# A change to a kernel

A Trainium2 kernel in raw Bass. Each change is traced through the code before it is run; then its result is given, and at the end why.

## The inputs

From the reference program:

~~~python
D_MODEL = 1024
BATCH = 1
SEQ = 512
DEPTH = 2
CONV_CH = D_MODEL // 2
CONV_WIDTH = 31
SGU_CH = D_MODEL // 2
SGU_GROUPS = 8
SGU_GROUP_CH = SGU_CH // SGU_GROUPS
SGU_CHUNK = 128
EVEN_IN = 2 * CONV_CH + 2 * SGU_CH
ATTN_GROUPS = ((128, 1), (512, 4), (2048, 16))
N_ATTN_GROUPS = len(ATTN_GROUPS)
HEADS_PER_GROUP = 8
HEAD_DIM = 128
ATTN_WIDTH = HEADS_PER_GROUP * HEAD_DIM
ODD_IN = N_ATTN_GROUPS * 3 * ATTN_WIDTH
ATTN_BLOCK = 128
ROT_DIM = HEAD_DIM // 4
ROPE_THETA = 500000.0
FFN_HIDDEN = ((-(-8 * D_MODEL // 3) + 255) // 256) * 256
N_EVEN = (DEPTH + 1) // 2
N_ODD = DEPTH // 2
DN_ALPHA = (2.0 * DEPTH) ** 0.25
DN_BETA = (8.0 * DEPTH) ** -0.25
LN_EPS = 1e-5
kernel_name = 'hybrid_conv_sgu_dilated_attn_deepnorm'
_drawn_inputs = setup_inputs
def setup_inputs(seed: int = 0) -> dict:
    key = jax.random.key(seed)
    ks = jax.random.split(key, 20)
    f32 = jnp.float32
    def nrm(k, shape, scale):
        return jax.random.normal(k, shape, f32) * scale
    x = jax.random.normal(ks[0], (BATCH, SEQ, D_MODEL), f32)
    positions = jnp.broadcast_to(jnp.arange(SEQ, dtype=jnp.int32), (BATCH, SEQ))
    ev_w_in = nrm(ks[1], (N_EVEN, D_MODEL, EVEN_IN), D_MODEL ** -0.5)
    ev_conv_w = nrm(ks[2], (N_EVEN, CONV_WIDTH, CONV_CH), CONV_WIDTH ** -0.5)
    ev_conv_b = nrm(ks[3], (N_EVEN, CONV_CH), 0.02)
    ev_conv_ln_g = 1.0 + nrm(ks[4], (N_EVEN, CONV_CH), 0.05)
    ev_conv_ln_b = nrm(ks[5], (N_EVEN, CONV_CH), 0.02)
    ev_sgu_ln_g = 1.0 + nrm(ks[6], (N_EVEN, SGU_CH), 0.05)
    ev_sgu_ln_b = nrm(ks[7], (N_EVEN, SGU_CH), 0.02)
    ev_w_spatial = nrm(ks[8], (N_EVEN, SGU_GROUPS, SGU_CHUNK, SGU_CHUNK), SGU_CHUNK ** -0.5)
    ev_b_spatial = 1.0 + nrm(ks[9], (N_EVEN, SGU_GROUPS, SGU_CHUNK), 0.1)
    ev_w_out = nrm(ks[10], (N_EVEN, CONV_CH + SGU_CH, D_MODEL), DN_BETA * (CONV_CH + SGU_CH) ** -0.5)
    od_w_qkv = nrm(ks[11], (N_ODD, D_MODEL, ODD_IN), D_MODEL ** -0.5)
    od_w_out = nrm(ks[12], (N_ODD, ATTN_WIDTH, D_MODEL), DN_BETA * ATTN_WIDTH ** -0.5)
    ffn_w_gate = nrm(ks[13], (DEPTH, D_MODEL, FFN_HIDDEN), D_MODEL ** -0.5)
    ffn_w_up = nrm(ks[14], (DEPTH, D_MODEL, FFN_HIDDEN), D_MODEL ** -0.5)
    ffn_w_down = nrm(ks[15], (DEPTH, FFN_HIDDEN, D_MODEL), DN_BETA * FFN_HIDDEN ** -0.5)
    ln_g = 1.0 + nrm(ks[16], (DEPTH, 2, D_MODEL), 0.05)
    ln_b = nrm(ks[17], (DEPTH, 2, D_MODEL), 0.02)
    return {'x': x, 'positions': positions,
            'ev_w_in': ev_w_in, 'ev_conv_w': ev_conv_w, 'ev_conv_b': ev_conv_b,
            'ev_conv_ln_g': ev_conv_ln_g, 'ev_conv_ln_b': ev_conv_ln_b,
            'ev_sgu_ln_g': ev_sgu_ln_g, 'ev_sgu_ln_b': ev_sgu_ln_b,
            'ev_w_spatial': ev_w_spatial, 'ev_b_spatial': ev_b_spatial, 'ev_w_out': ev_w_out,
            'od_w_qkv': od_w_qkv, 'od_w_out': od_w_out,
            'ffn_w_gate': ffn_w_gate, 'ffn_w_up': ffn_w_up, 'ffn_w_down': ffn_w_down,
            'ln_g': ln_g, 'ln_b': ln_b}
def setup_inputs(seed=0):
    import zlib
    import numpy as np
    out = dict(_drawn_inputs(seed))
    spreads = {}
    factors = {'ev_conv_b': 8.0,
     'ev_conv_ln_g': 6.241,
     'ev_conv_ln_b': 25.919,
     'ev_sgu_ln_g': 8.0,
     'ev_sgu_ln_b': 43.976,
     'ev_b_spatial': 3.469}
    for name, (base, spread) in spreads.items():
        noise = np.random.default_rng([zlib.crc32(name.encode()), seed]).standard_normal(out[name].shape)
        drawn = base * np.exp(spread * noise) if base else spread * noise
        out[name] = __import__('jax').numpy.asarray(drawn.astype(out[name].dtype))
    for name, factor in factors.items():
        out[name] = (out[name] * factor).astype(out[name].dtype)
    return out
~~~

## The kernel

This version passes the check below. Parts that the changes do not touch are left out, as marked.

~~~python
from contextlib import ExitStack
import numpy as np
import concourse.bass as bass
from concourse import mybir
F32 = mybir.dt.float32
F32R = mybir.dt.float32r
I32 = mybir.dt.int32
ACT = mybir.ActivationFunctionType
ALU = mybir.AluOpType
AXX = mybir.AxisListType.X
P = 128
D_MODEL = 1024
SEQ = 512
TILES = SEQ // P
KD = D_MODEL // P
CONV_CH = D_MODEL // 2
CONV_WIDTH = 31
PAD = CONV_WIDTH - 1
CC = CONV_CH // P
SGU_GROUPS = 8
GROUP_CH = CONV_CH // SGU_GROUPS
HEADS = 8
DH = 128
ROT = DH // 4
ROPE_THETA = 500000.0
NG = 3
DIL = 4
# ... lines 28 to 53 left out
C_MASK, C_L, C_LT, C_R, C_UT, C_FREQ, C_SIGN = 0, 512, 1024, 1536, 1540, 1668, 1669
# ... lines 55 to 77 left out
    half = ROT // 2
# ... lines 79 to 82 left out
def trunk(nc, x, positions, ev_w_in, ev_conv_w, ev_conv_b, ev_conv_ln_g, ev_conv_ln_b, ev_sgu_ln_g,
# ... lines 84 to 86 left out
    with ctx:
        def sb(name, shape, dt=F32, scope=ctx):
            return scope.enter_context(nc.sbuf_tensor(name, shape, dt))
        def sem(name):
            return ctx.enter_context(nc.semaphore(name))
        x_res = sb("x_res", [P, TILES, D_MODEL])
        xt_hi = sb("xt_hi", [P, KD, SEQ], F32R)
        xt_lo = sb("xt_lo", [P, KD, SEQ], F32R)
# ... lines 95 to 97 left out
        ident = sb("ident", [P, P])
        ones = sb("ones", [P, P])
# ... lines 100 to 105 left out
        mean_var = sb("mean_var", [P, TILES, 2])
# ... lines 107 to 109 left out
        shift = sb("shift", [P, TILES])
        std = sb("std", [P, TILES])
        rstd = sb("rstd", [P, TILES])
        eps = sb("eps", [P, 1])
        pq = ctx.enter_context(nc.psum_tensor("pq", [P, 4, 512], F32))
        ps = [pq[:, j, :] for j in range(4)]
        ps += [ctx.enter_context(nc.psum_tensor(f"ps{j}", [P, 512], F32)) for j in range(4, 8)]
        with ExitStack() as s:
            mix_hi = sb("mix_hi", [P, KD, SEQ], F32R, s)
            mix_lo = sb("mix_lo", [P, KD, SEQ], F32R, s)
            a_pad = sb("a_pad", [P, CC, PAD + SEQ], F32, s)
            acc = sb("acc", [P, CC, SEQ], F32, s)
            u_t = sb("u_t", [P, CC, SEQ], F32, s)
            v_tok = sb("v_tok", [P, TILES, CONV_CH], F32, s)
# ... lines 124 to 135 stand in the diff
            hidden = sb("hidden", [P, 1, SEQ], F32, s)
            rot_tmp = hidden[:, 0, :].rearrange("p (n t) -> p n t", n=4)
            pos_i = ones[:, :].bitcast(I32)
        with ExitStack() as s:
            ot_hi = sb("ot_hi", [P, QUAD, SEQ], F32R, s)
            ot_lo = sb("ot_lo", [P, QUAD, SEQ], F32R, s)
            probs = [sb(f"probs{j}", [P, BLOCKS * P], F32, s) for j in range(QUAD)]
            probs_t = sb("probs_t", [P, BLOCKS * P], F32, s)
            v_att = sb("v_att", [P, NG, TILES, QUAD * DH], F32, s)
            qk = sb("qk", [P, 2, 2, SEQ], F32, s)
            o_sum = sb("o_sum", [P, 2, SEQ], F32, s)
            rot = norm_g[:, :].rearrange("p (c t) -> p c t", c=2)
            cos_s, sin_s = norm_b[0:ROT, 0:SEQ], norm_b[0:ROT, SEQ:2 * SEQ]
# ... lines 149 to 163 left out
        w_used = sem("w_used")
# ... lines 165 to 168 left out
        par_loaded = sem("par_loaded")
        sgu_loaded = sem("sgu_loaded")
# ... lines 171 to 173 left out
        ones_set = sem("ones_set")
        pad_set = sem("pad_set")
        dve_link = sem("dve_link")
        par_turned = sem("par_turned")
        par_set = sem("par_set")
        wsp_turned = sem("wsp_turned")
        wsp_set = sem("wsp_set")
        xt_turned = sem("xt_turned")
        xt_hi_set = sem("xt_hi_set")
        xt_set = sem("xt_set")
        sig_set = sem("sig_set")
        a_set = sem("a_set")
        acc_set = sem("acc_set")
        v_in = sem("v_in")
# ... lines 188 to 193 stand in the diff
        g_set = sem("g_set")
        mixhi_set = sem("mixhi_set")
        mixlo_set = sem("mixlo_set")
        mean_done = sem("mean_done")
        xc_set = sem("xc_set")
        sq_set = sem("sq_set")
# ... lines 200 to 213 left out
        sum_begun = sem("sum_begun")
        tap_product = sem("tap_product")
        tap_added = sem("tap_added")
# ... lines 217 to 237 left out
        pt_done = sem("pt_done")
        pt_act = sem("pt_act")
        pt_dve = sem("pt_dve")
        o_done = sem("o_done")
        near_copied = sem("near_copied")
        o_set = sem("o_set")
# ... lines 244 to 253 stand in the diff
        def qk_slab(s, c=0):
            h, g = divmod(s, NG)
            return S_ATT + h // QUAD * TURN_SLABS + 2 * (h % QUAD * NG + g) + c
        def v_slab(turn, k):
            return S_ATT + turn * TURN_SLABS + QK_SLABS + k
        def scored(s):
# ... lines 260 to 269 left out
        def head_rows(head):
            return (ot_hi, ot_lo, head) if head < QUAD else (xt_hi, xt_lo, head - QUAD)
        def quarter(q):
            return q * 512, min(512, BLOCKS * P - q * 512)
        class Link:
            def __init__(self, eng, which):
                self.eng, self.sem, self.n = eng, which, 0
            def mark(self, ins):
                ins.then_inc(self.sem, 1)
                self.n = self.n + 1
                return self.n
            def wait(self, value=None):
                self.eng.wait_ge(self.sem, self.n if value is None else value)
# ... lines 283 to 317 left out
        def _(sp):
            def load_view(slab, turns, view):
                slot = slab % RING
                if slab >= RING:
                    sp.wait_ge(w_lo_ready, slab - RING + 1 + RING * turns)
                dst = w_stage[slot][:, :].rearrange("p (k n) -> p k n", k=view.shape[1])
                sp.dma_start(dst, view).then_inc(w_loaded[slot], 16)
            def load(slab):
                load_view(slab, 0, slab_view(slab))
            def load_ln(e, layer, which):
                if e:
                    sp.wait_ge(x_normed, 2 * SHIFT_TILES * e)
                    sp.wait_ge(x_normed_end, 2 * e)
                if e == 2:
                    sp.wait_ge(qk_set, HEADS * NG)
                for dst, src in ((norm_g, ln_g), (norm_b, ln_b)):
                    sp.dma_start(dst[:, :], src[layer, which:which + 1, :].partition_broadcast(P)
                                 ).then_inc(ln_loaded[e], 16)
            sp.dma_start(ident[:, :], ident_in).then_inc(ident_loaded, 16)
            for i in range(TILES):
                sp.dma_start(x_res[:, i, :], x[0, i * P:(i + 1) * P, :]).then_inc(x_loaded[i], 16)
                if i == 1:
                    load(0)
            for slab in range(1, RING):
# ... lines 342 to 353 stand in the diff
                             ev_b_spatial[0, h:h + 1, :].partition_broadcast(GROUP_CH)).then_inc(sgu_loaded, 16)
            load_ln(0, 0, 0)
            for slab in range(RING, S_UP0):
                load(slab)
            def load_up(first, layer):
                gate_up = [w[layer].rearrange("(k p) (s n) -> p k s n", p=P, n=P) for w in (ffn_w_gate, ffn_w_up)]
                with sp.Fori(0, N_UP // RING) as t:
                    for j in range(RING):
                        load_view(first + j, t, gate_up[j % 2][:, :, 2 * t + j // 2, :])
            def load_down(first, layer, e):
# ... lines 364 to 367 left out
                with sp.Fori(0, (N_DOWN - 2) // RING) as t:
# ... lines 369 to 371 left out
            for q in range(TILES):
                sp.dma_start(pos_i[q * ROT:(q + 1) * ROT], positions[:, q * P:(q + 1) * P].partition_broadcast(ROT)
# ... lines 374 to 382 left out
            for i in range(TILES):
                if i < 2:
                    sp.wait_ge(x_normed, 2 * (3 * SHIFT_TILES + i + 1))
                else:
                    sp.wait_ge(x_normed_end, 2 * (3 + i - 1))
                sp.dma_start(out[0, i * P:(i + 1) * P, :], x_res[:, i, :]).then_inc(out_stored, 16)
            sp.wait_ge(out_stored, 16 * TILES)
        @block.gpsimd
        def _(pool):
            pool.memset(ones[:, :], 1.0 / CONV_CH).then_inc(ones_set, 1)
            pool.memset(eps[:, :], EPS).then_inc(ones_set, 1)
            pool.memset(a_pad[:, :, 0:PAD], 0.0).then_inc(pad_set, 1)
            def split_low(slab, turns=0):
                pool.wait_ge(w_hi_ready, slab + 1 + RING * turns)
                pool.tensor_tensor(w_lo[slab % RING][:, :], w_stage[slab % RING][:, :],
                                   w_hi[slab % RING][:, :].bitcast(F32), ALU.subtract).then_inc(w_lo_ready, 1)
            def add_shift(e, i):
                for half in range(2):
                    xh = x_res[:, i, half * 512:(half + 1) * 512]
                    pool.wait_ge(x_gained, 2 * (e * SHIFT_TILES + i) + half + 1)
                    pool.tensor_tensor(xh, xh, norm_b[:, half * 512:(half + 1) * 512], ALU.add).then_inc(x_normed, 1)
# ... lines 404 to 413 left out
            for slab in range(S_UP0):
                split_low(slab)
                for n, c, w in conv_taps(slab):
                    if w == dve_taps[c]:
                        pool.wait_ge(sum_begun, c + 1)
                    pool.wait_ge(tap_product, n + 1)
                    if n:
                        pool.wait_ge(tap_added, n)
                    pool.tensor_tensor(acc[:, c, :], acc[:, c, :], mixed[:, n % 2, :], ALU.add).then_inc(tap_added, 1)
# ... lines 423 to 442 left out
        def _(pe):
            def slab_ready(slab, turns=0):
                pe.wait_ge(w_lo_ready, slab + 1 + RING * turns)
            def columns(slab, bank, tiles=(0, TILES)):
                hi, lo = (w[slab % RING][:, :].rearrange("p (k n) -> p k n", n=P) for w in (w_hi, w_lo))
                at = slice(tiles[0] * P, tiles[1] * P)
                for k in range(KD):
                    pe.matmul(ps[bank][:, at], hi[:, k, :], xt_hi[:, k, at], start=(k == 0), stop=False)
                    pe.matmul(ps[bank][:, at], hi[:, k, :], xt_lo[:, k, at], start=False, stop=False)
                    last = pe.matmul(ps[bank][:, at], lo[:, k, :], xt_hi[:, k, at], start=False, stop=(k == KD - 1))
                return last
            def columns_behind_norm(first, banks, e, turn=True, turns=0):
# ... lines 455 to 462 left out
                for j, bank in enumerate(banks):
                    columns(first + j, bank, (2, TILES)).then_inc(w_used, 1)
            def tokens(slab, base, width, bank, t_hi, t_lo, tile, first, end):
                hi, lo = (w[slab % RING][:, base:base + width] for w in (w_hi, w_lo))
                o = ps[bank][:, 0:width]
                pe.matmul(o, t_hi[:, tile * P:(tile + 1) * P], hi, start=first, stop=False)
                pe.matmul(o, t_hi[:, tile * P:(tile + 1) * P], lo, start=False, stop=False)
                return pe.matmul(o, t_lo[:, tile * P:(tile + 1) * P], hi, start=False, stop=end)
            def turn_x(e, i):
                for half in range(2):
# ... lines 473 to 475 left out
                    elif e:
                        pe.wait_ge(x_normed_end, 2 * (e - 1) + half + 1)
                    for c in range(4):
                        col = (4 * half + c) * P
                        last = pe.transpose(bank[:, c * P:(c + 1) * P], x_res[:, i, col:col + P], ident[:, :])
                    last.then_inc(xt_turned, 1)
            pe.wait_ge(ident_loaded, 16)
            for i in range(TILES):
                pe.wait_ge(x_loaded[i], 16)
                turn_x(0, i)
            pe.wait_ge(xt_set, 4)
# ... lines 487 to 504 stand in the diff
                if c >= 2:
                    pe.wait_ge(a_set, c - 1)
                for j in range(2):
                    slab_ready(slab + j)
# ... lines 509 to 522 stand in the diff
                last.then_inc(w_used, 1)
# ... lines 524 to 539 stand in the diff
                        half = (h % 2) * GROUP_CH
                        last = pe.matmul(ps[4 + pair][half:half + GROUP_CH, n * P:(n + 1) * P],
                                         v_tok[:, n, h * GROUP_CH:(h + 1) * GROUP_CH], wsp_t[:, h, :],
# ... lines 543 to 550 stand in the diff
                    slab_ready(slab)
                    if half == 0:
                        pe.wait_ge(mixlo_set, 2 * s + 2)
                    for i in range(TILES):
                        for k in range(2):
                            row = CC + 2 * s + k
                            last = tokens(slab, 512 * k, 512, i + 4 * half, mix_hi[:, row, :], mix_lo[:, row, :],
                                          i, s == 0 and k == 0, False)
                        if half == 0 and s == 0 and i == 1:
                            pe.wait_ge(xc_set, CC)
                            spatial(CC - 1)
                        if half == 0 and s == 1 and i == 1:
                            pe.wait_ge(sq_sum_set, 1)
                            pe.matmul(ps[4][:, :], ones[:, :], acc[:, 0, :], start=True, stop=True
                                      ).then_inc(var_done, 1)
                    last.then_inc(w_used, 1)
            def both_halves(slab, t_hi, t_lo, row, i, first, end):
                for half in range(2):
                    last = tokens(slab, 512 * half, 512, i + 4 * half, t_hi[:, row, :], t_lo[:, row, :], i, first, end)
                return last
            def whole_rows(slab, t_hi, t_lo, row, order=range(TILES), first=False, banks_read=None):
# ... lines 572 to 576 left out
                last.then_inc(w_used, 1)
            pe.wait_ge(u_set, CC)
# ... lines 579 to 581 left out
            def finish_tiles(e, slab, t_hi, t_lo, row):
                for j in range(3):
                    slab_ready(slab + j)
                for i in range(TILES):
                    for j in range(3):
                        last = both_halves(slab + j, t_hi, t_lo, row + j, i, False, j == 2)
                        if i == TILES - 1:
                            last.then_inc(w_used, 1)
# ... lines 590 to 595 left out
            for k in range(CC):
                pe.wait_ge(mixlo_set, CC + k + 1)
# ... lines 598 to 600 left out
            def feed_forward(layer, up, down, e):
                done = layer * KF
                def product(slab, t, bank):
                    slab_ready(slab, t)
                    columns(slab, bank).then_inc(w_used, 1)
# ... lines 606 to 634 left out
            def scores(s):
                h, g = divmod(s, NG)
                q, key = qk[:, s % 2, 0, :], qk[:, s % 2, 1, :]
# ... lines 638 to 776 left out
        def _(act):
            def split_high(slab, turns=0):
                act.wait_ge(w_loaded[slab % RING], 16 * (slab // RING + 1) + 16 * turns)
                if slab >= RING:
                    act.wait_ge(w_used, slab - RING + 1 + RING * turns)
                act.activation(w_hi[slab % RING][:, :], w_stage[slab % RING][:, :], ACT.Copy).then_inc(w_hi_ready, 1)
# ... lines 783 to 788 left out
            def norm(e, following):
                def root(i):
# ... lines 791 to 796 left out
                    act.activation(std[:, i:i + 1], sq_sum[:, i:i + 1], ACT.Sqrt, bias=eps[:, 0:1],
                                   scale=1.0 / D_MODEL).then_inc(ln_std, 1)
                def scale(i):
                    act.wait_ge(ln_scale, e * SHIFT_TILES + i + 1)
                    act.activation(x_res[:, i, :], x_res[:, i, :], ACT.Identity, bias=shift[:, i:i + 1],
                                   scale=rstd[:, i:i + 1]).then_inc(x_scaled, 1)
# ... lines 803 to 829 left out
            act.wait_ge(ones_set, 2)
# ... lines 831 to 836 left out
            for slab in range(1, RING):
                split_high(slab)
            def multiply_taps(slab):
                for n, c, w in conv_taps(slab):
                    if w == dve_taps[c]:
                        act.wait_ge(a_set, c + 1)
                    if n >= 2:
                        act.wait_ge(tap_added, n - 1)
                    at = c * CONV_WIDTH + w
                    act.activation(mixed[:, n % 2, :], a_pad[:, c, w:w + SEQ], ACT.Copy, scale=par[:, at:at + 1]
                                   ).then_inc(tap_product, 1)
            def split_and_taps(slab):
                split_high(slab)
                multiply_taps(slab)
            for c in range(CC):
                act.wait_ge(w_used, S_IN + 2 * c + 2)
                if c >= 2:
                    act.wait_ge(a_set, c - 1)
# ... lines 855 to 861 stand in the diff
            split_and_taps(12)
            split_and_taps(13)
            split_high(14)
            for i in range(TILES):
                if i < TILES - 1:
# ... lines 867 to 882 stand in the diff
                if c == 1:
                    for cc in range(CC):
                        act.wait_ge(xc_set, cc + 1)
                        act.activation(acc[:, cc, :], a_pad[:, cc, 0:SEQ], ACT.Square).then_inc(sq_set, 1)
# ... lines 887 to 893 stand in the diff
                    act.wait_ge(mixlo_set, CC + c - 1)
                act.activation(mixed[:, c % 2, :], a_pad[:, c, 0:SEQ], ACT.Silu, scale=par[:, gain + c:gain + c + 1],
                               bias=par[:, offset + c:offset + c + 1]).then_inc(silu_set, 1)
                act.wait_ge(silu_set, c + 1)
                act.activation(mix_hi[:, c, :], mixed[:, c % 2, :], ACT.Copy).then_inc(mixhi_set, 1)
                if c < 3:
                    split_high(21 + c)
            norm(0, S_UP0)
            def rotary_tables():
                for n, table in enumerate((sin_t, cos_t)):
# ... lines 904 to 907 left out
            def feed_forward(layer, up, down, e):
                done = layer * KF
                def chunk(t, j):
                    n = done + 2 * t + j
                    act.wait_ge(w_used, up + 4 * t + 2 * j + 1)
# ... lines 913 to 917 left out
                    act.activation(ht_hi[:, bass.ds(2 * t + j, 1), :], hidden[:, :, :], ACT.Copy).then_inc(hthi_set, 1)
# ... lines 919 to 933 left out
            def copy_qk(s):
                g = s % NG
                act.wait_ge(w_used, qk_slab(s) + 2)
                if s >= 2:
                    act.wait_ge(*scored(s - 2))
                for c in range(2):
                    src = ps[2 * (s % 2) + c][:, :]
                    dst = qk[:, s % 2, c, :]
                    if g:
                        src = src.rearrange("p (m r) -> p r m", r=DIL)
# ... lines 944 to 957 left out
            def copy_turned(h, q, bank):
                start, width = quarter(q)
                act.wait_ge(pt_done, 4 * h + q + 1)
                act.activation(turned_probs(h)[:, start:start + width], ps[bank][:, 0:width], ACT.Copy).then_inc(pt_act, 1)
            def copy_near(h, bank):
# ... lines 963 to 965 left out
                act.activation(o_sum[:, h % 2, :], ps[bank][:, :], ACT.Copy).then_inc(near_copied, 1)
            def o_high(h):
                t_hi, _, row = head_rows(h)
                act.wait_ge(o_set, h + 1)
                act.activation(t_hi[:, row, :], o_sum[:, h % 2, :], ACT.Copy).then_inc(othi_set, 1)
# ... lines 971 to 1028 left out
        def _(dve):
            link = Link(dve, dve_link)
            def x_low(e, i):
                for half in range(2):
# ... lines 1033 to 1035 left out
                    dve.tensor_tensor(xt_lo[:, 4 * half:4 * half + 4, i * P:(i + 1) * P],
                                      ps[i + 4 * half][:, :].rearrange("p (c n) -> p c n", n=P), hi.bitcast(F32),
                                      ALU.subtract).then_inc(xt_set, 1)
            def norm_in(e, i):
                if i < TILES - 1:
                    dve.wait_ge(acc_done, e * (TILES - 1) + i + 1)
                else:
                    dve.wait_ge(w_used, (S_UP0, S_ATT, S_UP1, N_SLABS)[e])
# ... lines 1044 to 1047 left out
                link.wait()
                dve.tensor_scalar(neg_mean[:, i:i + 1], row_sum[:, i, 0:1], row_sum[:, i, 1:2], -1.0 / D_MODEL,
                                  ALU.add, ALU.mult).then_inc(row_summed, 1)
            def norm_scale(e, i):
                dve.wait_ge(ln_std, e * TILES + i + 1)
                link.mark(dve.reciprocal(rstd[:, i:i + 1], std[:, i:i + 1]))
                link.wait()
                dve.tensor_tensor(shift[:, i:i + 1], neg_mean[:, i:i + 1], rstd[:, i:i + 1], ALU.mult
                                  ).then_inc(ln_scale, 1)
            def norm_gain(e, i):
# ... lines 1058 to 1060 left out
                for half in range(2):
                    xh, cols = x_res[:, i, half * 512:(half + 1) * 512], slice(half * 512, (half + 1) * 512)
                    dve.tensor_tensor(xh, xh, norm_g[:, cols], ALU.mult).then_inc(x_gained, 1)
# ... lines 1064 to 1069 left out
            def norm_short_end(e, i):
                dve.wait_ge(ln_std, e * TILES + i + 1)
                link.mark(dve.reciprocal(rstd[:, i:i + 1], std[:, i:i + 1]))
                link.wait()
                for cols in (slice(0, 512), slice(512, D_MODEL)):
                    dve.scalar_tensor_tensor(out=x_res[:, i, cols], in0=x_res[:, i, cols], scalar=rstd[:, i:i + 1],
                                             in1=norm_b[:, cols], op0=ALU.mult, op1=ALU.add).then_inc(x_normed_end, 1)
# ... lines 1077 to 1108 left out
                x_low(0, i)
            def gate_in(c):
                dve.wait_ge(sig_set, c + 1)
                dve.tensor_tensor(a_pad[:, c, PAD:PAD + SEQ], ps[2 * (c % 2)][:, :], sig[:, c % 2, :], ALU.mult
                                  ).then_inc(a_set, 1)
            self_tap = {}
            def taps(*steps):
# ... lines 1116 to 1132 stand in the diff
            dve.wait_ge(wsp_loaded, 16)
            for half in range(2):
                if half == 0:
                    dve.wait_ge(cst_loaded, 16)
                dve.wait_ge(wsp_turned, half + 1)
                dve.tensor_tensor(wsp_t[:, 4 * half:4 * half + 4, :],
                                  ps[5 + half][:, :].rearrange("p (h n) -> p h n", n=P),
# ... lines 1140 to 1182 stand in the diff
                dve.wait_ge(u_set, c + 1)
# ... lines 1184 to 1192 stand in the diff
                dve.wait_ge(mixhi_set, c + 1)
                dve.tensor_tensor(mix_lo[:, CC + c, :], mixed[:, c % 2, :], mix_hi[:, CC + c, :].bitcast(F32),
                                  ALU.subtract).then_inc(mixlo_set, 1)
            gated(0)
            gated(1)
            gated_low(0)
            gated_low(1)
            dve.wait_ge(mean_done, 1)
            for c in range(CC):
                dve.tensor_tensor(a_pad[:, c, 0:SEQ], acc[:, c, :], ps[7][:, :], ALU.subtract).then_inc(xc_set, 1)
            gated(2)
            gated(3)
            gated_low(2)
            gated_low(3)
            dve.wait_ge(sq_set, CC)
            link.mark(dve.tensor_tensor(acc[:, 2, :], acc[:, 2, :], acc[:, 3, :], ALU.add))
            link.mark(dve.tensor_tensor(acc[:, 0, :], acc[:, 0, :], acc[:, 1, :], ALU.add))
            link.wait()
            dve.tensor_tensor(acc[:, 0, :], acc[:, 0, :], acc[:, 2, :], ALU.add).then_inc(sq_sum_set, 1)
            dve.wait_ge(std_set, 1)
            link.mark(dve.reciprocal(sig[:, 0, :], sig[:, 0, :]))
            link.wait()
            dve.wait_ge(sq_set, CC)
            for c in range(CC):
                dve.tensor_tensor(a_pad[:, c, 0:SEQ], a_pad[:, c, 0:SEQ], sig[:, 0, :], ALU.mult).then_inc(y_set, 1)
            for c in range(CC):
                dve.wait_ge(mixhi_set, CC + c + 1)
                dve.tensor_tensor(mix_lo[:, c, :], mixed[:, c % 2, :], mix_hi[:, c, :].bitcast(F32), ALU.subtract
                                  ).then_inc(mixlo_set, 1)
            norm(0)
            def rotary_angles():
# ... lines 1224 to 1226 left out
                def turns_of(src, scale, phase):
                    link.mark(dve.tensor_scalar(k, src, scale, phase, ALU.mult, ALU.add))
                    link.wait()
                    link.mark(dve.tensor_scalar(k, k, ROUND_MAGIC, None, ALU.add))
                    link.wait()
                    link.mark(dve.tensor_scalar(k, k, -ROUND_MAGIC, None, ALU.add))
                    link.wait()
                def take(dst, src, part):
                    link.mark(dve.scalar_tensor_tensor(out=dst, in0=k, scalar=-part, in1=src, op0=ALU.mult, op1=ALU.add))
                    link.wait()
                link.mark(dve.tensor_copy(ang, pos_i))
                link.wait()
                link.mark(dve.tensor_scalar(ang, ang, cst[:, C_FREQ:C_FREQ + 1], None, ALU.mult))
                link.wait()
# ... lines 1241 to 1244 left out
                link.wait()
# ... lines 1246 to 1249 left out
                link.wait()
                for n, phase in enumerate((0.0, 0.25)):
# ... lines 1252 to 1257 left out
                    link.wait()
# ... lines 1259 to 1261 left out
                link.wait()
            def feed_forward(layer, e):
                done = layer * KF
                with dve.Fori(0, N_UP // RING) as t:
                    for j in range(2):
                        n = done + 2 * t + j
                        dve.wait_ge(gate_set, n + 1)
                        dve.wait_ge(w_used, (S_UP1 if layer else S_UP0) + 4 * t + 2 * j + 2)
# ... lines 1270 to 1286 left out
            def rotate(s):
                g = s % NG
                dve.wait_ge(qk_copied, s + 1)
                src = pq[0:ROT, 2 * (s % 2):2 * (s % 2) + 2, :]
# ... lines 1291 to 1300 left out
                if g:
                    src = src.rearrange("p c (m r) -> p c r m", r=DIL)
# ... lines 1303 to 1310 left out
            def maxima(h, far):
                st = st_far if far else st_near
                hq = h % QUAD
                pair = cst[:, C_MASK + 2 * P:C_MASK + 4 * P] if not far else cst[:, C_MASK:C_MASK + 2 * P]
                pair = pair.unsqueeze(1).broadcast_to([P, 2, 2 * P])
# ... lines 1316 to 1336 left out
            def merge(turn):
# ... lines 1338 to 1361 left out
                for h in range(QUAD):
                    ins = dve.tensor_tensor(fac_sel[:, :, h, :],
# ... lines 1364 to 1370 left out
            def weigh(h):
                hq = h % QUAD
                for i in range(TILES):
# ... lines 1374 to 1376 left out
                    ins = dve.tensor_scalar(far, far, fac_far[:, hq, i:i + 1], None, ALU.mult)
# ... lines 1378 to 1443 left out
~~~

## The check

Each version is built for the chip and then run in the instruction-level simulator with its race detector on. The run must end, and the outputs must be finite and agree with the reference within bounds. A version can fail by a data race, a semaphore race, a deadlock, NaN or inf, wrong values, a read of memory that it has not written, or a refusal by the build. The simulator fills memory that was never written with NaN and refuses most reads of bytes that still belong to an earlier tile.

## Change 1, to the kernel above

~~~diff
--- before.py
+++ after.py
@@ -124,12 +124,10 @@
             wsp_raw = sb("wsp_raw", [P, SGU_GROUPS, P], F32, s)
             wsp_t = sb("wsp_t", [P, SGU_GROUPS, P], F32, s)
             b_sp = sb("b_sp", [P, CC, P], F32, s)
-            sgu_g = sb("sgu_g", [P, CONV_CH], F32, s)
-            sgu_b = sb("sgu_b", [P, CONV_CH], F32, s)
             sig = sb("sig", [P, 2, SEQ], F32, s)
             mixed = sb("mixed", [P, 2, SEQ], F32, s)
             par_rows = sb("par_rows", [P, 512 + P], F32, s)
-            par = sb("par", [P, CC * CONV_WIDTH + 12], F32, s)
+            par = sb("par", [P, CC * CONV_WIDTH + 5 * CC], F32, s)
         with ExitStack() as s:
             ht_hi = sb("ht_hi", [P, KF, SEQ], F32R, s)
             ht_lo = sb("ht_lo", [P, KF, SEQ], F32R, s)
@@ -188,6 +186,9 @@
         v_gelu = sem("v_gelu")
         v_var = sem("v_var")
         v_std = sem("v_std")
+        v_scale = sem("v_scale")
+        offset_summed = sem("offset_summed")
+        offset_set = sem("offset_set")
         v_set = sem("v_set")
         u_set = sem("u_set")
         sv_done = sem("sv_done")
@@ -244,10 +245,13 @@
         othi_set = sem("othi_set")
         ot_set = sem("ot_set")
         block = ctx.enter_context(nc.Block())
-        dve_taps = (8, 22)
+        dve_taps = (10, 26)
         pool_taps = [(c, w) for c in range(2) for w in range(dve_taps[c], CONV_WIDTH)]
         chunk_taps = [CONV_WIDTH - n for n in dve_taps]
-        after_slab = {5: 3, 6: 3, 7: 3, 8: 3, 9: 3, 10: 3, 11: 3, 12: 2, 13: 2, 14: 2, 15: 5}
+        after_slab = dict.fromkeys(range(5, 18), 2)
+        v_banks = (4, 5, 0, 1)
+        u_banks = (2, 3, 0, 1)
+        CONV_B, CONV_G, CONV_O, SGU_G, SGU_B = (CC * CONV_WIDTH + n * CC for n in range(5))
         def conv_taps(slab):
             start = sum(count for s, count in after_slab.items() if s < slab)
             return [(n, *pool_taps[n]) for n in range(start, start + after_slab.get(slab, 0))]
@@ -342,12 +346,10 @@
                 load(slab)
             sp.dma_start(cst[:, :], const_in).then_inc(cst_loaded, 16)
             sp.dma_start(par_rows[0:CONV_WIDTH, 0:CONV_CH], ev_conv_w[0]).then_inc(par_loaded, 16)
-            for n, src in enumerate((ev_conv_b, ev_conv_ln_g, ev_conv_ln_b)):
+            for n, src in enumerate((ev_conv_b, ev_conv_ln_g, ev_conv_ln_b, ev_sgu_ln_g, ev_sgu_ln_b)):
                 sp.dma_start(par_rows[4 * n:4 * n + 4, CONV_CH:CONV_CH + P],
                              src[0].rearrange("(c p) -> c p", p=P)).then_inc(par_loaded, 16)
             sp.dma_start(wsp_raw[:, :, :], ev_w_spatial[0].rearrange("h t s -> t h s")).then_inc(wsp_loaded, 16)
-            sp.dma_start(sgu_g[:, :], ev_sgu_ln_g.partition_broadcast(P)).then_inc(sgu_loaded, 16)
-            sp.dma_start(sgu_b[:, :], ev_sgu_ln_b.partition_broadcast(P)).then_inc(sgu_loaded, 16)
             for h in range(SGU_GROUPS):
                 half = (h % 2) * GROUP_CH
                 sp.dma_start(b_sp[half:half + GROUP_CH, h // 2, :],
@@ -487,18 +489,26 @@
             slab_ready(0)
             columns(0, 0, (0, 2))
             def turn_parameters():
-                pe.wait_ge(par_loaded, 16 * 4)
+                pe.wait_ge(par_loaded, 16 * 6)
                 for c in range(CC):
                     pe.transpose(ps[4][:, c * CONV_WIDTH:(c + 1) * CONV_WIDTH],
                                  par_rows[0:CONV_WIDTH, c * P:(c + 1) * P], ident[0:CONV_WIDTH, 0:CONV_WIDTH])
-                pe.transpose(ps[4][:, CC * CONV_WIDTH:CC * CONV_WIDTH + 12], par_rows[0:12, CONV_CH:CONV_CH + P],
-                             ident[0:12, 0:12]).then_inc(par_turned, 1)
+                pe.transpose(ps[4][:, CC * CONV_WIDTH:CC * (CONV_WIDTH + 5)], par_rows[0:5 * CC, CONV_CH:CONV_CH + P],
+                             ident[0:5 * CC, 0:5 * CC]).then_inc(par_turned, 1)
                 pe.wait_ge(wsp_loaded, 16)
                 for half in range(2):
                     for h in range(4):
                         last = pe.transpose(ps[5 + half][:, h * P:(h + 1) * P], wsp_raw[:, 4 * half + h, :],
                                             ident[:, :])
                     last.then_inc(wsp_turned, 1)
+            def sum_spatial():
+                pe.wait_ge(ones_set, 1)
+                pe.wait_ge(wsp_set, 2)
+                for h in range(SGU_GROUPS):
+                    half = (h % 2) * GROUP_CH
+                    last = pe.matmul(ps[5][half:half + GROUP_CH, h // 2 * P:(h // 2 + 1) * P], ones[:, 0:GROUP_CH],
+                                     wsp_t[:, h, :], start=True, stop=True)
+                last.then_inc(offset_summed, 1)
             pe.wait_ge(xt_set, 2 * TILES)
             for c in range(CC):
                 slab = S_IN + 2 * c
@@ -509,14 +519,18 @@
                     columns(slab + j, 2 * (c % 2) + j, (2 if c + j == 0 else 0, TILES)).then_inc(w_used, 1)
                 if c == 0:
                     turn_parameters()
+                if c == 1:
+                    sum_spatial()
             pe.wait_ge(par_set, 1)
-            pe.wait_ge(wsp_set, 2)
+            pe.wait_ge(offset_set, 1)
             for s in range(4):
                 slab = S_IN + 8 + s
                 slab_ready(slab)
                 for i in range(TILES):
+                    if s == 0 and i == 2:
+                        pe.wait_ge(a_set, 3)
                     for k in range(2):
-                        last = tokens(slab, 512 * k, 512, 4 + i, xt_hi[:, 2 * s + k, :], xt_lo[:, 2 * s + k, :],
+                        last = tokens(slab, 512 * k, 512, v_banks[i], xt_hi[:, 2 * s + k, :], xt_lo[:, 2 * s + k, :],
                                       i, s == 0 and k == 0, s == 3 and k == 1)
                     if s == 3 and i < TILES - 1:
                         last.then_inc(v_in, 1)
@@ -524,16 +538,11 @@
             for c in range(CC):
                 slab = S_IN + 12 + c
                 slab_ready(slab)
-                if c % 2 == 0:
-                    pe.wait_ge(a_set, 3 + c // 2)
-                columns(slab, c).then_inc(w_used, 1)
-            pe.wait_ge(ones_set, 1)
-            pe.wait_ge(v_gelu, TILES)
-            for c, (which, count) in enumerate(((tap_added, chunk_taps[0]), (tap_added, len(pool_taps)),
-                                                (acc_set, 1), (acc_set, 2))):
-                pe.wait_ge(which, count)
-                last = pe.matmul(ps[7][:, :], ones[:, :], acc[:, c, :], start=(c == 0), stop=(c == CC - 1))
-            last.then_inc(mean_done, 1)
+                if c == 0:
+                    pe.wait_ge(a_set, 4)
+                if c >= 2:
+                    pe.wait_ge(v_gelu, c + 1)
+                columns(slab, u_banks[c]).then_inc(w_used, 1)
             def spatial(pair):
                 for n in range(TILES):
                     for h in (2 * pair, 2 * pair + 1):
@@ -543,8 +552,16 @@
                                          start=True, stop=True)
                 last.then_inc(sv_done, 1)
             pe.wait_ge(v_set, TILES)
+            pe.wait_ge(sum_begun, 2)
             for pair in range(CC - 1):
+                if pair == CC - 2:
+                    pe.wait_ge(acc_set, 1)
                 spatial(pair)
+            for c, (which, count) in enumerate(((tap_added, chunk_taps[0]), (tap_added, len(pool_taps)),
+                                                (acc_set, 1), (acc_set, 2))):
+                pe.wait_ge(which, count)
+                last = pe.matmul(ps[7][:, :], ones[:, :], acc[:, c, :], start=(c == 0), stop=(c == CC - 1))
+            last.then_inc(mean_done, 1)
             def gating_rows(half):
                 for s in range(2):
                     slab = S_OUT0 + 2 * half + s
@@ -855,7 +872,7 @@
                 act.activation(sig[:, c % 2, :], ps[2 * (c % 2) + 1][:, :], ACT.Sigmoid).then_inc(sig_set, 1)
                 if c == 0:
                     act.wait_ge(par_turned, 1)
-                    act.activation(par[:, :], ps[4][:, 0:CC * CONV_WIDTH + 12], ACT.Copy).then_inc(par_set, 1)
+                    act.activation(par[:, :], ps[4][:, 0:CC * (CONV_WIDTH + 5)], ACT.Copy).then_inc(par_set, 1)
                     act.wait_ge(par_set, 1)
                 split_and_taps(2 * c + 4)
                 split_and_taps(2 * c + 5)
@@ -867,16 +884,20 @@
                     act.wait_ge(v_in, i + 1)
                 else:
                     act.wait_ge(w_used, S_IN + 12)
-                act.activation(v_tok[:, i, :], ps[4 + i][:, :], ACT.Gelu).then_inc(v_gelu, 1)
+                act.activation(v_tok[:, i, :], ps[v_banks[i]][:, :], ACT.Gelu).then_inc(v_gelu, 1)
             multiply_taps(14)
             split_high(15)
             act.wait_ge(v_var, TILES)
             act.activation(std[:, 0:TILES], mean_var[:, :, 1], ACT.Sqrt, bias=eps[:, 0:1]).then_inc(v_std, 1)
             multiply_taps(15)
+            act.wait_ge(v_scale, 1)
+            for i in range(TILES):
+                act.activation(v_tok[:, i, :], v_tok[:, i, :], ACT.Identity, bias=shift[:, i:i + 1],
+                               scale=rstd[:, i:i + 1]).then_inc(v_set, 1)
             for c in range(CC):
                 act.wait_ge(w_used, S_IN + 12 + c + 1)
-                act.activation(u_t[:, c, :], ps[c][:, :], ACT.Gelu).then_inc(u_set, 1)
-                split_high(16 + c)
+                act.activation(u_t[:, c, :], ps[u_banks[c]][:, :], ACT.Gelu).then_inc(u_set, 1)
+                split_and_taps(16 + c)
             for c in range(CC):
                 act.wait_ge(g_set, c + 1)
                 act.activation(mix_hi[:, CC + c, :], mixed[:, c % 2, :], ACT.Copy).then_inc(mixhi_set, 1)
@@ -887,7 +908,7 @@
             split_high(20)
             act.wait_ge(var_done, 1)
             act.activation(sig[:, 0, :], ps[4][:, :], ACT.Sqrt, bias=eps[:, 0:1]).then_inc(std_set, 1)
-            gain, offset = CC * CONV_WIDTH + 4, CC * CONV_WIDTH + 8
+            gain, offset = CONV_G, CONV_O
             for c in range(CC):
                 act.wait_ge(y_set, c + 1)
                 if c >= 2:
@@ -1116,17 +1137,17 @@
                 for c, w in steps:
                     src = a_pad[:, c, w:w + SEQ]
                     weight = par[:, c * CONV_WIDTH + w:c * CONV_WIDTH + w + 1]
-                    bias = par[:, CC * CONV_WIDTH + c:CC * CONV_WIDTH + c + 1]
+                    bias = par[:, CONV_B + c:CONV_B + c + 1]
+                    part = ps[6 + c % 2][:, :]
+                    last = w == (dve_taps[c] if c < 2 else CONV_WIDTH) - 1
                     if w == 0:
-                        ins = dve.tensor_scalar(acc[:, c, :], src, weight, bias, ALU.mult, ALU.add)
+                        ins = dve.tensor_scalar(part, src, weight, bias, ALU.mult, ALU.add)
                     else:
                         link.wait(self_tap[c])
-                        ins = dve.scalar_tensor_tensor(out=acc[:, c, :], in0=src, scalar=weight, in1=acc[:, c, :],
-                                                       op0=ALU.mult, op1=ALU.add)
-                    if c < 2 and w == dve_taps[c] - 1:
-                        ins.then_inc(sum_begun, 1)
-                    elif w == CONV_WIDTH - 1:
-                        ins.then_inc(acc_set, 1)
+                        ins = dve.scalar_tensor_tensor(out=acc[:, c, :] if last else part, in0=src, scalar=weight,
+                                                       in1=part, op0=ALU.mult, op1=ALU.add)
+                    if last:
+                        ins.then_inc(sum_begun if c < 2 else acc_set, 1)
                     else:
                         self_tap[c] = link.mark(ins)
             gate_in(0)
@@ -1140,43 +1161,44 @@
                                   cst[:, C_UT:C_UT + P].unsqueeze(1).broadcast_to([P, 4, P]), ALU.mult).then_inc(wsp_set, 1)
             dve.wait_ge(a_set, 1)
             dve.wait_ge(par_set, 1)
-            taps(*((0, w) for w in range(dve_taps[0])))
+            dve.wait_ge(wsp_set, 2)
+            taps(*((0, w) for w in range(6)))
             gate_in(1)
             dve.wait_ge(a_set, 2)
-            ahead = 8
-            taps(*((1, w) for w in range(dve_taps[1] - ahead)))
+            taps(*(step for w in range(4) for step in ((0, 6 + w), (1, w))))
+            taps(*((1, 4 + w) for w in range(6)))
             gate_in(2)
+            dve.wait_ge(offset_summed, 1)
+            dve.wait_ge(sgu_loaded, 16 * SGU_GROUPS)
+            offsets = slice(SGU_B, SGU_B + CC)
+            link.mark(dve.tensor_scalar(par[:, offsets], par[:, offsets], float(CONV_CH), None, ALU.mult))
+            link.wait()
+            for c in range(CC):
+                ins = dve.scalar_tensor_tensor(out=b_sp[:, c, :], in0=ps[5][:, c * P:(c + 1) * P],
+                                               scalar=par[:, SGU_B + c:SGU_B + c + 1], in1=b_sp[:, c, :],
+                                               op0=ALU.mult, op1=ALU.add)
+            ins.then_inc(offset_set, 1)
             dve.wait_ge(a_set, 3)
-            taps(*(step for w in range(ahead) for step in ((1, dve_taps[1] - ahead + w), (2, w))))
+            taps(*(step for w in range(7) for step in ((1, 10 + w), (2, w))))
             gate_in(3)
             dve.wait_ge(a_set, 4)
-            rest = [(2, w) for w in range(ahead, CONV_WIDTH)] + [(3, w) for w in range(CONV_WIDTH)]
-            rest.sort(key=lambda step: step[1] - (ahead if step[0] == 2 else 0))
-            before, between = 42, 1
+            taps(*(step for w in range(9) for step in ((1, 17 + w), (2, 7 + w))))
+            rest = [(2, w) for w in range(16, CONV_WIDTH)] + [(3, w) for w in range(CONV_WIDTH)]
+            rest.sort(key=lambda step: step[1] - (16 if step[0] == 2 else 0))
+            before, after = 6, 8
             taps(*rest[:before])
-            rest = rest[before:]
-            def some_taps():
-                taps(*rest[:between])
-                del rest[:between]
-            dve.wait_ge(sgu_loaded, 16 * (2 + SGU_GROUPS))
             for i in range(TILES):
                 dve.wait_ge(v_gelu, i + 1)
                 link.mark(dve.bn_stats(stats[:, 6 * (i % 2):6 * (i % 2) + 6], v_tok[:, i, :]))
                 link.wait()
                 dve.bn_aggr(mean_var[:, i, :], stats[:, 6 * (i % 2):6 * (i % 2) + 6]).then_inc(v_var, 1)
-                some_taps()
-            for i in range(TILES):
-                if i == 0:
-                    dve.wait_ge(v_var, TILES)
-                link.mark(dve.scalar_tensor_tensor(out=v_tok[:, i, :], in0=v_tok[:, i, :], scalar=mean_var[:, i, 0:1],
-                                                   in1=sgu_g[:, :], op0=ALU.subtract, op1=ALU.mult))
+            taps(*rest[before:before + after])
             dve.wait_ge(v_std, 1)
             link.mark(dve.reciprocal(rstd[:, 0:TILES], std[:, 0:TILES]))
             link.wait()
-            for i in range(TILES):
-                dve.scalar_tensor_tensor(out=v_tok[:, i, :], in0=v_tok[:, i, :], scalar=rstd[:, i:i + 1],
-                                         in1=sgu_b[:, :], op0=ALU.mult, op1=ALU.add).then_inc(v_set, 1)
-            taps(*rest)
+            dve.scalar_tensor_tensor(out=shift[:, 0:TILES], in0=mean_var[:, :, 0], scalar=-1.0, in1=rstd[:, 0:TILES],
+                                     op0=ALU.mult, op1=ALU.mult).then_inc(v_scale, 1)
+            taps(*rest[before + after:])
             dve.wait_ge(tap_added, len(pool_taps))
             def gated(c):
                 dve.wait_ge(sv_done, c + 1)
@@ -1184,9 +1206,11 @@
                 if c >= 2:
                     dve.wait_ge(mixhi_set, c - 1)
                     dve.wait_ge(mixlo_set, c - 1)
-                link.mark(dve.tensor_tensor(mixed[:, c % 2, :].rearrange("p (n t) -> p n t", t=P),
-                                            ps[4 + c][:, :].rearrange("p (n t) -> p n t", t=P),
-                                            b_sp[:, c, :].unsqueeze(1).broadcast_to([P, TILES, P]), ALU.add))
+                link.mark(dve.scalar_tensor_tensor(out=mixed[:, c % 2, :].rearrange("p (n t) -> p n t", t=P),
+                                                   in0=ps[4 + c][:, :].rearrange("p (n t) -> p n t", t=P),
+                                                   scalar=par[:, SGU_G + c:SGU_G + c + 1],
+                                                   in1=b_sp[:, c, :].unsqueeze(1).broadcast_to([P, TILES, P]),
+                                                   op0=ALU.mult, op1=ALU.add))
                 link.wait()
                 dve.tensor_tensor(mixed[:, c % 2, :], mixed[:, c % 2, :], u_t[:, c, :], ALU.mult).then_inc(g_set, 1)
             def gated_low(c):
~~~

### Trace

1. Hunks in order.
 - Buffers: `sgu_g`, `sgu_b` removed; `par` widened from 136 to 144 columns.
 - Semaphores `v_scale`, `offset_summed`, `offset_set` added.
 - `dve_taps` is (10, 26), `after_slab` gives 2 taps for slabs 5..17; `v_banks`, `u_banks` and the column names are new.
 - SP: five parameter vectors into `par_rows`, two `sgu_loaded` loads gone.
 - PE: 20-row transpose into ps[4]; `sum_spatial` into ps[5]; v tokens into banks 4,5,0,1; u into 2,3,0,1; the mean group in ps[7] moves behind `spatial(0..2)`.
 - ACT: `par` copy wider; gelus read the new banks; it normalises `v_tok`; taps follow slabs 16 and 17.
 - DVE: tap partial sums live in `ps[6 + c % 2]`, only the last tap writes `acc`; offsets are folded into `b_sp`; the statistics and scale code is rewritten; `gated` multiplies by the SGU gain.

2. Parameters. Rows 4n..4n+3 for n=0..4 fill rows 0..19. The loads number 1+5=6, matching `par_loaded, 16 * 6`. The transposes fill 4*31=124 columns plus 20, giving 144, equal to the width of `par`. CONV_B=124, CONV_G=128, CONV_O=132, SGU_G=136, SGU_B=140. The old gain and offset columns were also 128 and 132. Every column is written before `par_set`.

3. Is the algebra of the offset right? `ones` holds 1/512, so ps[5] holds rowsum/512. DVE multiplies the SGU_B columns by 512, then forms `ps[5]*b + b_sp`. Channel h*64+j sits at partition (h%2)*64+j of column h//2 in `par`, in `b_sp` and in ps[5] alike. `gated` then gives gain*(W·vnorm) + offset. ACT computes v*rstd + (-mean*rstd). Both agree with normalising, then applying gain and bias, then mixing. `sgu_loaded` now receives 8 increments of 16, and the wait is 16*8.

4. Operand rules. Each new VectorE instruction takes one tensor from PSUM at most: `in1=part` with `in0=src` in SBUF, `in0=ps[5]` with `b_sp`, `in0=ps[4+c]` with `b_sp`. The outputs into PSUM are fp32, which the Trainium skill's PSUM page allows.

5. Tap counts. Chain 0: 6+4=10. Chain 1: 4+6+7+9=26. Chain 2: 7+9=16, then 16..30 in `rest`. Chain 3: 0..30 in `rest`. Pool taps: 21+5=26, and 13 slabs of 2 make 26. All of them have an ACT `multiply_taps` call: slabs 5..13, 14, 15, then 16 and 17 through `split_and_taps(16 + c)`.

6. Does a wait cycle arise? Pool's n=0 tap at slab 5 waits `sum_begun` 1, set by tap (0,9). DVE reaches it after `gate_in(1)`, which needs slabs 2 and 3, already split. ACT's n=2 at slab 6 waits `tap_added` 1, after `sig_set` 2 is given. Pool's n=21 falls at slab 15 and waits `sum_begun` 2, set by (1,25), which comes before any `v_gelu` wait on DVE. `split_low(15)` precedes it, so PE's slab 15 is not blocked. `offset_summed` is raised by PE in c=1, and `offset_set` comes before `gate_in(3)`. No cycle appears among the printed waits.

7. Banks 4 and 5. PE overwrites bank 4 after `par_set` 1 and bank 5 after `offset_set`. `sum_spatial` writes bank 5 after `wsp_set` 2, when DVE has read it. `spatial(0)` and `spatial(1)` follow `v_set` 4, which follows all the v gelus on ACT.

8. Banks 0..3. Tokens i=2,3 use banks 0 and 1 after `a_set` 3, which implies that `sig_set` 3 has been met. The u columns for c=0,1 use 2 and 3 after `a_set` 4; c=2 waits `v_gelu` 3 for bank 0 and c=3 waits `v_gelu` 4 for bank 1. Ordered.

9. Bank 6 as a running sum. DVE's first tap (0,0) comes after `wsp_set` 2, so the turned spatial weights in ps[6] have been read. Chain 2 begins at (2,0) after (0,9). PE's next write there is `spatial(2)`, guarded by `acc_set` 1. Which tap raises that? The sort key is w-16 for chain 2 and w for chain 3, so the order is (2,16),(3,0),(2,17),(3,1)... (2,30),(3,14), then (3,15)..(3,30). The first `acc_set` is therefore (2,30), the last access of chain 2 to bank 6. That guard holds.

10. Bank 7 as a running sum. Chain 1 ends with (1,25). Chain 3 uses `part = ps[7]` from (3,0) to (3,30); the final tap still reads it and raises `acc_set` to 2. Who else touches ps[7] meanwhile? The mean group: `pe.matmul(ps[7][:, :], ones[:, :], acc[:, c, :], start=(c == 0), ...)`. By hand:
 - c=0 waits `tap_added` 21, then writes ps[7] with start=True;
 - c=1 waits `tap_added` 26, then writes ps[7];
 - c=2 waits `acc_set` 1, then writes ps[7];
 - only c=3 waits `acc_set` 2.
 The last PE wait on DVE before c=0 is `acc_set` 1 ahead of `spatial(2)`. At that value chain 3 still owes (3,14)..(3,30), 17 whole-bank taps that read ps[7], all but the last also writing it.

11. Could something else hold PE back until (3,30)? `tap_added` comes from Pool, which waits `tap_product`, `w_hi_ready` and `sum_begun`, none above `sum_begun` 2. ACT's products at slabs 16 and 17 depend on `w_used`, `v_scale` and `tap_added`; `v_scale` precedes `taps(*rest[before + after:])`. `sv_done` is raised by PE itself. No path from `acc_set` 2 reaches the c=0, 1 or 2 matmul. PE's write to bank 7 is unordered with DVE's reads and writes of the same bytes. Besides the collision, a mean matmul would be overwritten by a tap, or chain 3 would pick up the mean as its sum.

12. The remaining code closes: `spatial(3)` writes bank 7 only after `xc_set` CC, when DVE has read the mean, and `var_done` in bank 4 follows `sq_sum_set`, behind `gated(0)` on DVE. ACT's in-place `v_tok` waits `v_scale`, which follows all the statistics reads.

13. Weighing. Space shrinks, operands are legal, and no wait cycle was found. The unordered use of ps[7] between DVE's chain 3 and PE's first three mean matmuls needs no odd schedule, since 17 taps remain after the only guard. Wrong values would follow from the same fault, but the race detector should meet it first. The forecast is a data race on PSUM bank 7.

Verdict before the run: it fails with a data race (chance of passing: 4 in 100).

### Result

The version failed with a data race.

~~~text
PsumBankConflict: PSUM bank conflict (core 0): PE WRITE(ps7) and the earlier DVE WRITE(ps7) both use PSUM bank 7, partitions 0-31, and nothing orders them: the earlier instruction is DVE instruction #111 and engine PE is only synchronized with DVE instructions through #110.
Prior Instruction I-7386 : DVE TensorScalarPtr wait:S[dve_link]>=84 out=[dt.float32@ps7_set:[[512, 128], [1, 512]]] in=[dt.float32@a_pad_set+1640:[[2168, 128], [1, 512]], dt.float32@par_set+107:[[144, 128], [1, 1]], dt.float32@ps7_set:[[512, 128], [1, 512]]] op0=AluOpType.mult reverse0=False op1=AluOpType.add reverse1=False apply_transpose=False is_tensor_scalar_addr=False is_scalar_tensor_tensor=True is_tensor_tensor_scan=False negate_second_output=False  update:S[dve_link]++1
Current Instruction I-1373 :  PE Matmult wait:S[tap_added]>=21 out=[dt.float32@ps7_set:[[512, 128], [1, 512]]] in=[dt.float32@acc_set:[[2048, 128], [1, 512]], dt.float32@ones_set:[[128, 128], [1, 128]]] start_tensor_calc=True stop_tensor_calc=False tile_size=(128, 128) tile_position=(0, 0) 
~~~

## Trying a fix

Step 10 found this fault. The prior instruction's weight `par_set+107` is tap (3,14), DVE instruction #111, still writing `ps7`; the current PE matmul, waiting only `tap_added` 21, is c=0 of the mean. PE is ordered through #110, tap (2,30), by `acc_set` 1. It must wait for `acc_set` 2.

~~~diff
--- before.py
+++ after.py
@@ -558,4 +558,5 @@
                     pe.wait_ge(acc_set, 1)
                 spatial(pair)
+            pe.wait_ge(acc_set, 2)
             for c, (which, count) in enumerate(((tap_added, chunk_taps[0]), (tap_added, len(pool_taps)),
                                                 (acc_set, 1), (acc_set, 2))):
~~~

`acc_set` 2 is raised by tap (3,30), the last DVE access to `ps[7]` before the mean is read, so all four mean matmuls now follow chain 3. DVE reaches that tap after `v_gelu` and `v_std` only, and PE has by then issued the v and u products and `spatial(2)`, so no cycle arises. Banks 4 to 6 keep their guards. The remaining risk is a later fault that the race hid, in the gating or the folded SGU gain and offset. Chance of passing: 88 in 100.

The patched version passed the check.

The run confirms that the wait on `acc_set` 2 removes the conflict and brings no deadlock in the simulator; the patched version was not run on a chip. It gives up overlapping the first three mean matmuls with chain 3's last taps. "It must wait" holds only while the mean stays in `ps[7]`. "after `v_gelu` and `v_std` only" is false: DVE also waits for `offset_summed`, which PE raises at c=1, among others.

## Why change 1 failed

The deciding rule is in the message: two engines use one PSUM bank and nothing orders them. Before the change the tap sums lived in `acc`, in SBUF, so `ps[7]` had no DVE writer here; its earlier user was the gelu of v tile 3, and `pe.wait_ge(v_gelu, TILES)` covered that.

A chip would be exposed too: the Trainium skill's PSUM page says a TensorE and a VectorE write overlapping in one bank and quadrant raise `PSUM_COLLISION`.

The trace in hindsight. The verdict was right, and so was the kind of failure. Step 10 decided it, with "At that value chain 3 still owes (3,14)..(3,30), 17 whole-bank taps". The message falls on that very boundary, which also bears out the sort order of step 9.

Recounted, these hold: 26 pool taps, 144 columns of `par`, and `tap_added` 21 for c=0.

Step 6 speaks only of "the printed waits", with some lines left out; the patched version, which keeps those waits and adds one, ends without deadlock. Its pass also bears out, for the simulator, the algebra of step 3 and the bank orders of steps 7 to 9. The corrupted sums of step 11 were not seen in any run. The trace named no second fault, and none showed once this one was mended.

To carry over. When partial sums move from SBUF into a PSUM bank, list every access that another engine makes to that bank. Check that each one that shares a quadrant with the sum is ordered against every access of the sum, as by coming before the sum's first access or after its last one. For a group of matmuls that writes that same bank after the sum, the first matmul must be ordered after the sum's last access, not just the last.
